# A change to a kernel

A Trainium2 kernel in raw Bass. Each change is traced through the code before it is run; then its result is given, and at the end why.

## The inputs

From the reference program:

~~~python
D_MODEL = 1024
BATCH = 1
SEQ = 256
DEPTH = 1
A_HEAD_DIM = 64
A_HEADS = D_MODEL // A_HEAD_DIM
A_GROUP_SIZE = 4
A_KV_HEADS = A_HEADS // A_GROUP_SIZE
A_WIDTH = A_HEADS * A_HEAD_DIM
A_KV_WIDTH = A_KV_HEADS * A_HEAD_DIM
CMP_BLOCK = 32
CMP_STRIDE = 16
SEL_BLOCK = 64
N_SELECT = 16
WINDOW = 512
Q_BLOCK = 128
FORCE_SCORE = 1.0e4
POOL_WINDOWS = (2, 4, 8, 16)
B_WIDTH = D_MODEL
POOL_GROUP = B_WIDTH // len(POOL_WINDOWS)
HG_EXPAND = 128
C_WIDTH = D_MODEL
HG_HEADS = C_WIDTH // HG_EXPAND
HG_VDIM = C_WIDTH // HG_HEADS
HG_CHUNK = 64
N_BRANCH = 3
BRANCH_WIDTH = D_MODEL
NORM_EPS = 1e-6
SPLIT_SIZES = (
    A_WIDTH,
    A_KV_WIDTH, A_KV_WIDTH,
    A_KV_WIDTH, A_KV_WIDTH,
    A_KV_WIDTH, A_KV_WIDTH,
    3 * A_HEADS,
    A_WIDTH,
    B_WIDTH, B_WIDTH,
    C_WIDTH, C_WIDTH, C_WIDTH, C_WIDTH,
    N_BRANCH * D_MODEL,
)
SPLIT_POINTS = tuple(int(v) for v in np.cumsum(SPLIT_SIZES)[:-1])
N_IN = int(sum(SPLIT_SIZES))
_drawn_inputs = setup_inputs
def setup_inputs(seed: int = 0) -> dict:
    key = jax.random.key(seed)
    ks = jax.random.split(key, 14)
    def nrm(k, shape, s):
        return jax.random.normal(k, shape, jnp.float32) * s
    return {
        'x': nrm(ks[0], (BATCH, SEQ, D_MODEL), 1.0),
        'pre_norm': 1.0 + nrm(ks[1], (DEPTH, D_MODEL), 0.05),
        'w_in': nrm(ks[2], (DEPTH, D_MODEL, N_IN), D_MODEL ** -0.5),
        'cmp_pe_k': nrm(ks[3], (DEPTH, CMP_BLOCK, A_HEAD_DIM), 0.1),
        'cmp_pe_v': nrm(ks[4], (DEPTH, CMP_BLOCK, A_HEAD_DIM), 0.1),
        'cmp_w_k': nrm(ks[5], (DEPTH, CMP_BLOCK, A_HEAD_DIM, A_HEAD_DIM), (CMP_BLOCK * A_HEAD_DIM) ** -0.5),
        'cmp_w_v': nrm(ks[6], (DEPTH, CMP_BLOCK, A_HEAD_DIM, A_HEAD_DIM), (CMP_BLOCK * A_HEAD_DIM) ** -0.5),
        'pool_w': nrm(ks[7], (DEPTH, len(POOL_WINDOWS), POOL_GROUP, POOL_GROUP), POOL_GROUP ** -0.5),
        'pool_scale': 1.0 + nrm(ks[8], (DEPTH, B_WIDTH), 0.1),
        'hgrn_lb_logits': nrm(ks[9], (DEPTH, C_WIDTH), 1.0),
        'hgrn_norm': 1.0 + nrm(ks[10], (DEPTH, C_WIDTH), 0.05),
        'w_branch': nrm(ks[11], (DEPTH, N_BRANCH, BRANCH_WIDTH, D_MODEL), BRANCH_WIDTH ** -0.5),
        'w_out': nrm(ks[12], (DEPTH, D_MODEL, D_MODEL), D_MODEL ** -0.5),
        'post_norm': 1.0 + nrm(ks[13], (DEPTH, D_MODEL), 0.05),
    }
def setup_inputs(seed=0):
    import zlib
    import numpy as np
    out = dict(_drawn_inputs(seed))
    spreads = {}
    factors = {}
    for name, (base, spread) in spreads.items():
        noise = np.random.default_rng([zlib.crc32(name.encode()), seed]).standard_normal(out[name].shape)
        drawn = base * np.exp(spread * noise) if base else spread * noise
        out[name] = __import__('jax').numpy.asarray(drawn.astype(out[name].dtype))
    for name, factor in factors.items():
        out[name] = (out[name] * factor).astype(out[name].dtype)
    return out
~~~

## The kernel

This version passes the check below. Parts that the changes do not touch are left out, as marked.

~~~python
from contextlib import ExitStack
import concourse.bass as bass
from concourse import mybir
F32 = mybir.dt.float32
F32R = mybir.dt.float32r
BF16 = mybir.dt.bfloat16
ALU = mybir.AluOpType
ACT = mybir.ActivationFunctionType
AX_X = mybir.AxisListType.X
P = 128
D = 1024
T = 256
KC = D // P
TT = T // P
SLAB = 256
HEADS, HEAD, GROUPS = 16, 64, 4
HPG = HEADS // GROUPS
CB, CS = 32, 16
NCMP = (T - CB) // CS + 1
CROWS = GROUPS * NCMP + 1
SCALE = HEAD ** -0.5
HG = 8
EPS = 1e-6
WINDOWS = (2, 4, 8, 16)
RADIX = (16, 4)
STEPS = ((0, 3, 1), (3, 2, 2), (5, 1, 3))
C_Q, C_KC, C_VC, C_KS, C_VS, C_KW, C_VW = 0, 1024, 1280, 1536, 1792, 2048, 2304
C_GATE, C_ASILU, C_BV, C_BSILU = 2560, 2608, 3632, 4656
C_HQ, C_HF, C_HI, C_CSILU, C_MERGE = 5680, 6704, 7728, 8752, 9776
GATES = 3 * HEADS
WIDE = SLAB + GATES
HALF_K = KC // 2
PAIR = 2 * SLAB
K_MASK, K_BLOCK, K_ID, K_ONE = 0, 384, 512, 640
K_CMASK, K_VALID, K_COUNT = 768, 798, 800
K_ROWS, K_ALL = 864, 868
K_CAUSAL = K_ALL
K_SEL = K_CAUSAL + P
K_COLS = K_SEL + GROUPS * P
V_PRE, V_LB, V_HN, V_PS, V_PEK, V_PEV = 0, 8, 16, 24, 32, 64
V_ALL = 96
# ... lines 42 to 57 left out
SLABS = plan_slabs()
NS = len(SLABS)
FIRST_A, FIRST_B = 4, 5
WHERE = {(s[0], s[1]) + tuple(s[4:]): i for i, s in enumerate(SLABS)}
TWO_BANKS = {"vwk": (0, WIDE), "vw": (1, WIDE), "hvk": (0, PAIR), "hv": (1, PAIR), "mk": (0, PAIR), "merge": (1, PAIR),
             "bk": (0, PAIR), "branch": (1, PAIR), "outk": (0, PAIR), "out": (1, PAIR)}
TOKEN_MAJOR = ("vs",) + tuple(TWO_BANKS)
SPLIT = ("hv", "merge", "branch", "out")
BY_ACT = ("f", "hq", "hv", "vs", "vw", "bv", "kc", "vc", "q", "ks", "kw", "silu", "merge", "out")
BY_DVE = ("ks", "kw", "q", "silu", "branch", "out")
ACT_READS = [sum(1 + (x[0] in SPLIT) for x in SLABS[:i + 1] if x[0] in BY_ACT) for i in range(NS)]
DVE_READS = [sum(1 + (x[0] in SPLIT) for x in SLABS[:i + 1] if x[0] in BY_DVE) for i in range(NS)]
HALVES = [sum(x[0] in SPLIT for x in SLABS[:i + 1]) for i in range(NS)]
U0 = 9
LN_AT = (1, 4, 4, 4)
SCAN_AT = (2, 5, 6, 8)
MUL_AT = (7, 10, 11, 14, 15, 18, 19, 22)
RSTD_AT = (15, 19, 22, 26)
NORM_AT = (16, 20, 23, 27)
CK, CV, CX, SC, TURN = 27, 28, 29, 31, 34
H0 = 32
G0 = 36
NU = HG * TT
WARM = 18
def trunk(nc, x, small, consts, w_in, cmp_w, pool_w, w_branch, w_out, post_norm, out):
    ctx = ExitStack()
    with ctx:
        def sb(name, shape, dt=F32):
            return ctx.enter_context(nc.sbuf_tensor(name, shape, dt))
        def sem(name):
            return ctx.enter_context(nc.semaphore(name))
        ps = ctx.enter_context(nc.psum_tensor("ps", [P, 8, 512], F32))
        ps_flat = ps[:].rearrange("p a b -> p (a b)")
        W = sb("W", [P, 3, KC, SLAB])
        WH = sb("WH", [P, 3, KC, SLAB], F32R)
        WL = sb("WL", [P, 2, KC, SLAB], F32R)
# ... lines 94 to 97 left out
        with nc.sbuf_tensor("QS1", [P, 8, T], F32R) as QS1, nc.sbuf_tensor("skip", [P, 4, 2048], F32), \
                nc.sbuf_tensor("QS0", [P, 8, T], F32R) as QS0, nc.sbuf_tensor("KS", [P, 2, GROUPS, 2, T], F32R) as KS:
            pass
        R = sb("R", [P, 8, 2048])
        OC = sb("OC", [P, HG, T])
        PM = sb("PM", [P, 2, 640])
        PT1 = sb("PT1", [P, 768])
        CP = sb("CP", [P, 2048])
        BR = sb("BR", [P, 2, 512])
        VV = sb("VV", [P, 2, TT, SLAB])
        CVD = sb("CVD", [P, 4, GROUPS * HEAD])
        CKS = sb("CKS", [P, 2, GROUPS, 16], F32R)
        TG = sb("TG", [P, 2, 512])
        K = sb("K", [P, K_ALL])
        V = sb("V", [P, V_ALL])
        MB = sb("MB", [P, P])
        GT = sb("GT", [P, TT, GATES])
        st = sb("st", [P, 176])
        HK = R[:, 0, :].rearrange("p (h t) -> p h t", h=HG)
        HA = R[:, 1, :].rearrange("p (h t) -> p h t", h=HG)
        HQ = R[:, 2, :].rearrange("p (h t) -> p h t", h=HG)
        HV = R[:, 3, :].rearrange("p (i n) -> p i n", i=TT)
        DEC = [R[:, 4 + 2 * b:6 + 2 * b, :].rearrange("p a n -> p (a n)") for b in range(2)]
        TOP = [CVD[:, 2 * b:2 * b + 2, :] for b in range(2)]
        HALF = [d[:, 0:512].rearrange("p (h t) -> p h t", h=2) for d in DEC]
        OWN = [[d[:, 512 + 1280 * r:1024 + 1280 * r].rearrange("p (h t) -> p h t", h=2) for r in range(2)] for d in DEC]
        REACH = [[d[:, 1024 + 1280 * r:1792 + 1280 * r].rearrange("p (h t) -> p h t", h=2) for r in range(2)]
                 for d in DEC]
        SMALL_K = [d[:, 3072:3584].rearrange("p (h t) -> p h t", h=2) for d in DEC]
        SMALL_Q = [d[:, 3584:4096].rearrange("p (h t) -> p h t", h=2) for d in DEC]
        xin = R[:, 4, :].rearrange("p (i n) -> p i n", i=TT)
        sq = R[:, 5, :].rearrange("p (i n) -> p i n", i=TT)
        causal = R[:, 6, 0:P]
        QS = [QS0, QS1]
        BV = HA
        RHO = BR[:, 0, :].rearrange("p (a n) -> p a n", a=4)
        PP = R[:, 2, 0:1536].rearrange("p (a n) -> p a n", a=2)
        M = R[:, 3, :].rearrange("p (i n) -> p i n", i=TT)
        WC = R[:, 4, :].rearrange("p (a j e) -> p a j e", a=2, e=HEAD)
        SEL = R[:, 3, 0:GROUPS * P]
        OA = R[:, 4, :].rearrange("p (c t) -> p c t", c=KC)
        PW = OC[:].rearrange("p h t -> p (h t)").rearrange("p (g k n) -> p g k n", g=4, k=2)
        MX = BV
        WA = R[:, 3, 1024:1536].rearrange("p (c t) -> p c t", c=2)
        WB = R[:, 3, 1536:2048].rearrange("p (c t) -> p c t", c=2)
        XR = R[:, 0, :].rearrange("p (i n) -> p i n", i=TT)
        POST = R[:, 1, 0:D]
        Y = R[:, 4, :].rearrange("p (i n) -> p i n", i=TT)
        OUT = R[:, 6, :].rearrange("p (i n) -> p i n", i=TT)
        SQ = TG[:, 0, :].rearrange("p (e t) -> p e t", e=2)
        RS = TG[:, 1, :].rearrange("p (e t) -> p e t", e=2)
        PTS = [PM[:].rearrange("p a b -> p (a b)")[:, 0:768], PT1[:]]
        U = PM[:].rearrange("p a b -> p (a b)")[:, 768:1280]
        XB = CP[:, 0:2 * CS * CROWS].rearrange("p (v j n) -> p v j n", v=2, n=CROWS)
        CSB = R[0:CROWS, 2, 1536:1536 + HEAD]
        CKF = CP[64:128, 1536:1536 + GROUPS * NCMP].rearrange("p (g c) -> p g c", g=GROUPS)
        st_cb = st[64:128, 172:173]
        SM = CP[:, 1024:1504].rearrange("p (i h c) -> p i h c", i=TT, h=HEADS)
        PC = CP[:, 0:1024].rearrange("p (i h c) -> p i h c", i=TT, h=HEADS)
        PCT = CP[:, 1024:2048].rearrange("p (g t) -> p g t", g=GROUPS)
        ident = K[:, K_ID:K_ID + P]
        ones = K[:, K_ONE:K_ONE + P]
        st_x, st_r = st[:, 0:2], st[:, 2:4]
        st_lb = st[:, 8:48].rearrange("p (a h) -> p a h", a=5)
        st_hn, st_ps = st[:, 48:56], st[:, 56:64]
        st_eps = st[:, 64:65]
        st_nb = st[:, 66:74].rearrange("p (a n) -> p a n", a=2)
        st_sum = st[:, 74:82].rearrange("p (a n) -> p a n", a=2)
        st_w = st[:, 82:90].rearrange("p (a n) -> p a n", a=2)
        st_mx, st_cs = st[:, 90:122], st[:, 122:154]
        st_o = st[:, 154:162].rearrange("p (i n) -> p i n", i=TT)
        st_t, st_q = st[:, 162:164], st[:, 164:166]
        st_t4 = st[:, 166:170]
        s_zero = sem("zeros_ready")
        s_small, s_consts, s_xr, s_post = sem("small_in"), sem("consts_in"), sem("xr_in"), sem("post_in")
        s_x = [sem(f"x_in{i}") for i in range(TT)]
        s_first, s_hi0a, s_hi0b = sem("first_half_in"), sem("first_hi_act"), sem("first_hi_dve")
        s_lo0, s_lo0p = sem("first_lo"), sem("first_lo_pool")
        s_lbe, s_root, s_last, s_osq = sem("lb_exp"), sem("out_root"), sem("last_product"), sem("last_squares")
        s_land = [sem(f"slab_in{i}") for i in range(3)]
        s_cw, s_sel = sem("cmp_w_in"), sem("spread_in")
        s_pw, s_out = sem("pool_w_in"), sem("out_done")
        s_xt, s_prod = sem("x_turned"), sem("slab_product")
        s_hp, s_hpv, s_hss = sem("hg_scores"), sem("hg_values"), sem("hg_squares")
        s_cpe, s_pos, s_ckf = sem("cmp_pe"), sem("cmp_positions"), sem("ck_full")
        s_as, s_at, s_apv = sem("at_scores"), sem("at_turned"), sem("at_values")
        s_pmix = sem("pool_mixed")
        s_hi, s_read_a, s_bhi = sem("w_hi"), sem("act_read"), sem("branch_hi")
        s_hx, s_ac = sem("x_hi"), sem("act_chain")
        s_ln, s_hexp, s_hsq, s_hrs = sem("hg_ln"), sem("hg_exp"), sem("hg_sq"), sem("hg_rstd")
        s_cexp, s_exp, s_apt, s_aoa = sem("cmp_exp"), sem("at_exp"), sem("at_pt_act"), sem("at_out")
        s_pct_a, s_gt = sem("pct_act"), sem("gates_tanh")
        s_mhi, s_mfin = sem("merged_hi"), sem("merged_done")
        s_lo, s_read_v, s_blo, s_mlo = sem("w_lo"), sem("dve_read"), sem("branch_lo"), sem("merged_lo")
        s_dc, s_init, s_lx, s_xn = sem("dve_chain"), sem("dve_init"), sem("x_lo"), sem("x_normed")
        s_fk, s_scan, s_hmul, s_hmask = sem("f_done"), sem("hg_scan"), sem("hg_mul"), sem("hg_masked")
        s_hoc, s_hn = sem("hg_out"), sem("hg_normed")
        s_ckh, s_ck, s_cv = sem("ck_hi"), sem("ck_lo"), sem("cv_out")
        s_csm, s_cpc, s_pct = sem("cmp_sm"), sem("cmp_probs"), sem("pct_dve")
        s_cvd, s_nb, s_aw, s_apv2 = sem("cvd_out"), sem("at_max"), sem("at_weight"), sem("at_pt_dve")
        s_br = sem("branch_out")
        s_px, s_gg = sem("pool_out"), sem("gates_done")
        s_half, s_mturn = sem("first_rows"), sem("merged_turned")
        s_fin, s_lbd, s_fin_ss = sem("final"), sem("lb_ready"), sem("out_squares")
        s_sub, s_scl, s_pool, s_madd = sem("hg_sub"), sem("at_scaled"), sem("pool_in"), sem("merged_add")
        s_pc = sem("pool_chain")
        def slab_source(s):
            kind, n, w, col = SLABS[s][:4]
            src = {"in": w_in[0], "out": w_out[0]}.get(w)
            if src is None:
                src = w_branch[0, w]
            if kind in TWO_BANKS:
                half, wide = TWO_BANKS[kind]
                return src[D // 2 * half:D // 2 * half + D // 2, col:col + wide].rearrange("(k p) n -> p k n", p=P)
            return src[:, col:col + SLAB].rearrange("(k p) n -> p k n", p=P)
        def slab_view(slot, s):
            if SLABS[s][0] in TWO_BANKS:
                wide = TWO_BANKS[SLABS[s][0]][1]
                return slot.rearrange("p k n -> p (k n)")[:, 0:HALF_K * wide].rearrange("p (k n) -> p k n", n=wide)
            return slot
        def bank(s):
            return ps[:, s % 2, :]
        def head(h):
            return h // 2, h % 2, h // HPG
        def queries(h, i):
            return QS[h // 8][:, h % 8, P * i:P * i + P]
        def rows(s, c):
            return ps[:, bank_of(s, c), :]
# ... lines 226 to 228 left out
        def query_halves(s):
            n = SLABS[s][1]
            q = QS[n // 2][:].rearrange("p (m e) t -> p m e t", e=2)[:, 2 * (n % 2):2 * (n % 2) + 2]
            b = bank(s).rearrange("p (m t) -> p m t", m=2)
            return [(b[64 * e:64 * e + 64], q[64 * e:64 * e + 64, :, e], q[64 - 64 * e:128 - 64 * e, :, e])
                    for e in range(2)]
        def key_halves(s, part):
            a = 0 if SLABS[s][0] == "ks" else 1
            k = KS[:, part, :, a].rearrange("p (m e) t -> p m e t", e=2)
            b = bank(s).rearrange("p (m t) -> p m t", m=2)
            return [(b[64 * e:64 * e + 64], k[64 * e:64 * e + 64, :, e], k[64 - 64 * e:128 - 64 * e, :, e])
                    for e in range(2)]
        block = ctx.enter_context(nc.Block())
        @block.sync
        def _(sp):
            def load_slab(s):
                if s >= 3:
                    sp.wait_ge(s_lo, s - 2)
                if s == 3:
                    sp.wait_ge(s_lo0p, 1)
                sp.dma_start(slab_view(W[:, s % 3], s), slab_source(s)).then_inc(s_land[s % 3], 16)
            for i in range(TT):
                sp.dma_start(xin[:, i, :], x[0, P * i:P * i + P, :]).then_inc(s_x[i], 16)
            src = slab_source(0)
            sp.dma_start(W[:, 0, 0:FIRST_A, :], src[:, 0:FIRST_A, :]).then_inc(s_first, 16)
            sp.dma_start(W[:, 0, FIRST_A:KC, :], src[:, FIRST_A:KC, :]).then_inc(s_land[0], 16)
            load_slab(1)
            load_slab(2)
            sp.dma_start(K[:, 0:K_ID], consts[:, 0:K_ID]).then_inc(s_consts, 16)
            sp.dma_start(K[:, K_CMASK:K_ALL], consts[:, K_CMASK:K_ALL]).then_inc(s_consts, 16)
            sp.dma_start(causal, consts[:, K_CAUSAL:K_CAUSAL + P]).then_inc(s_consts, 16)
            for s in range(NS):
                if s + 3 < NS:
                    load_slab(s + 3)
                if s == U0 + 11 + 3:
                    sp.wait_ge(s_hp, 12)
                    for a in range(2):
                        sp.dma_start(WC[:, a], cmp_w[a].rearrange("(j k) d e -> (k d) j e", k=2)).then_inc(s_cw, 16)
                if s == U0 + NU + 2:
                    sp.wait_ge(s_hpv, NU)
                    sp.dma_start(SEL[0:CROWS, :], consts[0:CROWS, K_SEL:K_SEL + GROUPS * P]).then_inc(s_sel, 16)
                if s == G0 - 2:
                    sp.wait_ge(s_br, 4)
                    for g in range(4):
                        sp.dma_start(PW[:, g], pool_w[0, g].rearrange("(k p) n -> p k n", p=P)).then_inc(s_pw, 16)
                if s == NS - 8:
                    sp.wait_ge(s_as, HEADS)
                    sp.wait_ge(s_br, 8)
                    sp.dma_start(XR, x[0].rearrange("(i p) n -> p i n", p=P)).then_inc(s_xr, 16)
                    sp.dma_start(POST, post_norm.to_broadcast((P, D))).then_inc(s_post, 16)
            for i in range(TT):
                for half in range(2):
                    n = slice(D // 2 * half, D // 2 * half + D // 2)
                    sp.wait_ge(s_fin, 2 * i + half + 1)
                    sp.dma_start(out[0, i * P:(i + 1) * P, n], OUT[:, i, n]).then_inc(s_out, 16)
            sp.wait_ge(s_out, 16 * 2 * TT)
        @block.gpsimd
        def _(pool):
            chain = [0]
            def link(ins):
                chain[0] += 1
                ins.then_inc(s_pc, 1)
                pool.wait_ge(s_pc, chain[0])
# ... lines 292 to 347 left out
            def scale_head(h):
                pool.wait_ge(s_aw, h + 1)
                w = st_w[:, h % 2]
                pp = PP[:, h % 2]
                for j in range(2):
                    pool.tensor_scalar(pp[:, 256 * j:256 * j + 256], pp[:, 256 * j:256 * j + 256],
                                       w[:, j:j + 1], None, ALU.mult)
                for j in range(2):
                    last = pool.tensor_scalar(pp[:, 512 + 128 * j:640 + 128 * j], pp[:, 512 + 128 * j:640 + 128 * j],
                                              w[:, 2 + j:3 + j], None, ALU.mult)
                last.then_inc(s_scl, 1)
            def add_merged(b, n):
                for c in range(2):
                    k = 4 * (2 - b) + 2 * n + c
                    pool.wait_ge(s_read_v, DVE_READS[WHERE[("branch", n, b)]] - 1 + c)
                    m = M[:, c, PAIR * n:PAIR * n + PAIR]
                    if b < 2:
                        pool.wait_ge(s_madd, k - 3)
                        pool.tensor_tensor(m, m, BR[:, c, :], ALU.add).then_inc(s_madd, 1)
                    else:
                        pool.tensor_copy(m, BR[:, c, :]).then_inc(s_madd, 1)
# ... lines 369 to 376 left out
        def _(act):
            chain = [0]
            def link(ins):
                chain[0] += 1
                ins.then_inc(s_ac, 1)
                act.wait_ge(s_ac, chain[0])
            def hi(s):
                act.wait_ge(s_land[s % 3], 16 * (s // 3 + 1))
                if s >= 3:
                    act.wait_ge(s_prod, s - 2)
                act.activation(slab_view(WH[:, s % 3], s), slab_view(W[:, s % 3], s), ACT.Copy).then_inc(s_hi, 1)
            def mix(s):
# ... lines 389 to 395 left out
                for p in range(4):
                    if s == U0 - 3 + 4 * p:
# ... lines 398 to 400 left out
                        for e in range(2):
                            act.activation(TOP[p % 2][:, e, 0:P], HK[:, 2 * p + e, 0:P], ACT.Exp,
                                           bias=HA[:, 2 * p + e, P - 1:P])
                        act.activation(DEC[p % 2], DEC[p % 2], ACT.Exp).then_inc(s_hexp, 1)
                for h in range(HG):
                    if s == U0 + 2 + 2 * h:
# ... lines 407 to 410 left out
                for p in range(HG // 2):
                    if s == RSTD_AT[p]:
# ... lines 413 to 416 left out
                        link(act.activation(rs, ps[:, 7, :], ACT.Ln, scale=1.0 / P, bias=st_eps))
                        act.activation(rs, rs, ACT.Exp, scale=-0.5).then_inc(s_hrs, 1)
                if s == CX - 1:
                    act.wait_ge(s_read_a, ACT_READS[WHERE[("vw", 0)]])
                    act.activation(GT[:], GT[:], ACT.Tanh, scale=0.5).then_inc(s_gt, 1)
                if s == CK:
                    act.wait_ge(s_ckf, 1)
# ... lines 424 to 443 left out
                if 0 <= h < HEADS and h % 2:
                    act.wait_ge(s_apv, h // 2 + 1)
                    act.activation(OA[:, h // 2, :], ps[:, 6, 0:T], ACT.Copy, scale=0.5).then_inc(s_aoa, 1)
                h = s - H0
                if 0 <= h < HEADS:
                    act.wait_ge(s_nb, h + 1)
                    if h >= 2:
                        act.wait_ge(s_at, h - 1)
                    pp, nb, sm = PP[:, h % 2], st_nb[:, h % 2], st_sum[:, h % 2]
                    for j in range(2):
                        act.activation(pp[:, 256 * j:256 * j + 256], ps[:, 2, 256 * j:256 * j + 256], ACT.Exp,
                                       bias=nb[:, j:j + 1], scale=SCALE, accum_out=sm[:, j:j + 1])
                    for j in range(2):
                        last = act.activation(pp[:, 512 + 128 * j:640 + 128 * j], ps[:, 3, 256 * j + 128:256 * j + 256],
                                              ACT.Exp, bias=nb[:, 2 + j:3 + j], scale=SCALE,
                                              accum_out=sm[:, 2 + j:3 + j])
                    last.then_inc(s_exp, 1)
                if s == SC + 1:
                    act.wait_ge(s_csm, 1)
                    sm = SM.rearrange("p i h c -> p (i h c)")
                    act.activation(sm, sm, ACT.Exp).then_inc(s_cexp, 1)
                if s >= 1 and SLABS[s - 1][0] == "silu":
                    n, b = SLABS[s - 1][1], SLABS[s - 1][4]
                    k = 4 * (2 - b) + n
                    act.wait_ge(s_br, k + 1)
                    if b < 2:
                        act.wait_ge(s_prod, WHERE[("branch", 1, b + 1)] + 1)
                    act.activation(bH[:, 2 * n:2 * n + 2, :].rearrange("p c t -> p (c t)"), BR[:, k % 2, :],
                                   ACT.Copy).then_inc(s_bhi, 1)
                for m in range(2):
                    if s == TURN_AT[m]:
                        act.wait_ge(s_mturn, m + 1)
                        act.wait_ge(s_prod, WHERE[("merge", 1, 0)] + 1)
                        for n in (2 * m, 2 * m + 1):
                            act.activation(hH[:, 2 * n:2 * n + 2, :].rearrange("p c t -> p (c t)"), ps[:, 4 + n, :],
                                           ACT.Copy, scale=0.5).then_inc(s_mhi, 1)
            def read(s):
                kind, n = SLABS[s][:2]
                if kind not in BY_ACT:
                    return
                if kind in SPLIT:
                    for c in range(2):
# ... lines 486 to 488 left out
                        if c:
                            act.wait_ge(s_prod, s + 1)
                        else:
                            act.wait_ge(s_half, HALVES[s])
                        if kind == "hv":
                            act.activation(HV[:, c, PAIR * n:PAIR * n + PAIR], rows(s, c), ACT.Copy).then_inc(s_read_a, 1)
                        elif kind == "merge":
                            act.activation(TG[:, c, :], rows(s, c), ACT.Tanh, scale=0.5).then_inc(s_read_a, 1)
                        else:
                            if c == 0:
                                act.activation(st_q[:, 0:1], st_eps, ACT.Sqrt)
                            act.activation(PP[:, c, 0:PAIR], rows(s, c), ACT.Square,
                                           accum_out=st_o[:, c, 0:1]).then_inc(s_read_a, 1)
                    return
                act.wait_ge(s_prod, s + 1)
# ... lines 504 to 542 left out
                elif kind == "silu":
# ... lines 544 to 547 left out
                    elif SLABS[s][4] < 2:
                        act.wait_ge(s_read_v, DVE_READS[WHERE[("branch", 1, SLABS[s][4] + 1)]] - 1 + tslot(s))
                    act.activation(TG[:, tslot(s), :], bank(s), ACT.Tanh, scale=0.5).then_inc(s_read_a, 1)
            act.dma_start(K[:, K_ID:K_CMASK], consts[:, K_ID:K_CMASK]).then_inc(s_small, 16)
            act.dma_start(V[:], small).then_inc(s_small, 16)
            act.wait_ge(s_init, 1)
            act.activation(st_q[:, 0:1], st_eps, ACT.Sqrt)
            for i in range(TT):
                act.wait_ge(s_x[i], 16)
                link(act.activation(sq[:, i, :], xin[:, i, :], ACT.Square, accum_out=st_x[:, i:i + 1]))
                act.activation(st_t[:, i:i + 1], st_x[:, i:i + 1], ACT.Sqrt, scale=1.0 / D,
                               bias=st_eps).then_inc(s_hx, 1)
            act.wait_ge(s_first, 16)
            act.activation(WH[:, 0, 0:FIRST_A, :], W[:, 0, 0:FIRST_A, :], ACT.Copy).then_inc(s_hi0a, 1)
            act.wait_ge(s_small, 32)
            for c in range(KC):
                act.wait_ge(s_xt, c // 2 + 1)
                act.activation(hH[:, c, :], ps[:, 2 + c // 2, 256 * (c % 2):256 * (c % 2) + 256], ACT.Copy,
                               scale=V[:, V_PRE + c:V_PRE + c + 1]).then_inc(s_hx, 1)
            hi(1)
            act.wait_ge(s_lbd, 1)
            act.activation(st_lb[:, 1], st_lb[:, 0], ACT.Exp).then_inc(s_lbe, 1)
            hi(2)
            for s in range(NS - 1):
                mix(s)
                read(s)
                if s + 3 < NS:
                    hi(s + 3)
            act.wait_ge(s_read_a, ACT_READS[NS - 2])
            for i in range(TT):
                act.wait_ge(s_last, i + 1)
                act.activation(PP[:, i, 0:PAIR], rows(NS - 1, i), ACT.Square, accum_out=st_o[:, i, 1:2]).then_inc(s_osq, 1)
                act.wait_ge(s_fin_ss, i + 1)
                act.activation(st_q[:, i:i + 1], st_t[:, i:i + 1], ACT.Sqrt, scale=1.0 / D,
                               bias=st_eps).then_inc(s_root, 1)
        @block.vector
        def _(dve):
            chain = [0]
            def link(ins):
                chain[0] += 1
                ins.then_inc(s_dc, 1)
                dve.wait_ge(s_dc, chain[0])
            def lo(s):
                dve.wait_ge(s_hi, s)
                if s >= 2:
                    dve.wait_ge(s_prod, s - 1)
                dve.tensor_tensor(slab_view(WL[:, s % 2], s), slab_view(W[:, s % 3], s), slab_view(WH[:, s % 3], s),
                                  ALU.subtract).then_inc(s_lo, 1)
            def forget(p):
                dve.wait_ge(s_read_a, ACT_READS[WHERE[("f", p)]])
                for h in range(2 * p, 2 * p + 2):
                    last = dve.tensor_scalar(OC[:, h, :], OC[:, h, :], st_lb[:, 4, h:h + 1], st_lb[:, 3, h:h + 1],
                                             ALU.mult, ALU.add)
                link(last)
                link(dve.tensor_scalar(HK[:, 2 * p:2 * p + 2, :], OC[:, 2 * p:2 * p + 2, :], 1.0, -1e-30,
                                       ALU.subtract, ALU.min))
                dve.tensor_scalar(OC[:, 2 * p:2 * p + 2, :], OC[:, 2 * p:2 * p + 2, :], 1e-18, None,
                                  ALU.max).then_inc(s_fk, 1)
            def multiply(s):
                for h in range(HG):
                    if s == MUL_AT[h]:
                        dve.wait_ge(s_hexp, h // 2 + 1)
                        dve.wait_ge(s_read_a, ACT_READS[WHERE[("hq", h // 2)]])
                        e, hp = h // 2 % 2, h % 2
                        for b, to in ((128, TOP), (64, HALF)):
                            ev = to[e][:, hp].rearrange("p (n w) -> p n w", w=2 * b)
                            qv = HQ[:, h].rearrange("p (n w) -> p n w", w=2 * b)
                            dve.tensor_tensor(ev[:, :, b:2 * b], ev[:, :, b:2 * b], qv[:, :, b:2 * b], ALU.mult)
                        for r, b in enumerate(RADIX):
                            qv = HQ[:, h].rearrange("p (n j w) -> p n j w", j=4, w=b)
                            ev = REACH[e][r][:, hp].rearrange("p (n j w) -> p n j w", j=6, w=b)
                            for at, count, far in STEPS:
                                dve.tensor_tensor(ev[:, :, at:at + count], ev[:, :, at:at + count], qv[:, :, far:4],
                                                  ALU.mult)
                        sq_ = SMALL_Q[e][:, hp]
                        dve.tensor_tensor(sq_, sq_, HQ[:, h], ALU.mult).then_inc(s_hmul, 1)
            def mix(s):
                if s in SCAN_AT:
                    p = SCAN_AT.index(s)
                    dve.wait_ge(s_ln, p + 1)
                    for h in range(2 * p, 2 * p + 2):
                        for i in range(TT):
                            last = dve.tensor_tensor_scan(HA[:, h, i * P:(i + 1) * P], ones,
                                                          OC[:, h, i * P:(i + 1) * P], 0.0, ALU.mult, ALU.add)
                    link(last)
                    dve.tensor_tensor(HK[:, 2 * p:2 * p + 2], HK[:, 2 * p:2 * p + 2], HA[:, 2 * p:2 * p + 2], ALU.subtract)
                    dve.scalar_tensor_tensor(
                        out=RHO[:, p], in0=OC[:, 2 * p:2 * p + 2, :].rearrange("p h (n w) -> p (h n) w", w=4)[:, :, 2],
                        scalar=0.5, in1=HA[:, 2 * p:2 * p + 2, :].rearrange("p h (n w) -> p (h n) w", w=4)[:, :, 1],
                        op0=ALU.mult, op1=ALU.add).then_inc(s_scan, 1)
                if 1 <= s <= 4:
                    forget(s - 1)
                for h in range(HG):
                    if s == NORM_AT[h // 2]:
                        dve.wait_ge(s_hrs, h // 2 + 1)
                        dve.wait_ge(s_hoc, h + 1)
                        dve.scalar_tensor_tensor(out=OC[:, h, :], in0=OC[:, h, :], scalar=st_hn[:, h:h + 1], in1=RS[:, h % 2],
                                                 op0=ALU.mult, op1=ALU.mult).then_inc(s_hn, 1)
                if s == CK:
                    dve.wait_ge(s_cpe, 2)
                    dve.tensor_copy(CSB, ps[0:CROWS, 6, 0:HEAD]).then_inc(s_cv, 1)
                    link(dve.tensor_copy(st_cb, ck_all[:, CROWS - 1:CROWS]))
                    dve.tensor_scalar(CKF, ck_out, st_cb, None, ALU.add).then_inc(s_ckf, 1)
                if s == CK + 1:
                    dve.wait_ge(s_ckh, 1)
# ... lines 653 to 656 left out
                if s == SC:
                    link(dve.memset(PC.rearrange("p i h c -> p (i h c)"), 0.0))
                    dve.wait_ge(s_gt, 1)
                    dve.tensor_scalar(GT[:], GT[:], 1.0, 0.5, ALU.add, ALU.mult).then_inc(s_gg, 1)
                if s == TURN:
                    dve.wait_ge(s_cpe, 5)
# ... lines 663 to 685 left out
            def early(s):
# ... lines 687 to 711 left out
                if 0 <= h < HEADS:
# ... lines 713 to 716 left out
                    link(dve.tensor_reduce(st_t4[:, 2:4], diagonal[:, 2:4], AX_X, ALU.max))
                    dve.tensor_scalar(st_nb[:, h % 2], st_t4, -SCALE, None, ALU.mult).then_inc(s_nb, 1)
                if s == SC + 1:
                    dve.wait_ge(s_cpe, 4)
# ... lines 721 to 734 left out
                    mxv = st_mx.rearrange("p (h c) -> p h c", c=1)
                    dve.tensor_tensor(smf, smf, mxv.to_broadcast((P, 32, NCMP)), ALU.subtract).then_inc(s_csm, 1)
                if s == SC + 2:
                    dve.wait_ge(s_cexp, 1)
                    dve.wait_ge(s_gg, 1)
                    smf = SM.rearrange("p i h c -> p (i h) c")
# ... lines 741 to 753 left out
            def late(s):
                h = s - H0
                if 0 <= h < HEADS:
                    dve.wait_ge(s_exp, h + 1)
                    if h >= 2:
                        dve.wait_ge(s_scl, h - 1)
                    w = st_w[:, h % 2]
                    link(dve.tensor_scalar(w, st_sum[:, h % 2], 1e-30, None, ALU.max))
                    link(dve.reciprocal(w, w))
                    dve.tensor_tensor(w[:, 0:2], w[:, 0:2], GT[:, 1, 3 * h + 1:3 * h + 3], ALU.mult)
                    dve.tensor_tensor(w[:, 2:4], w[:, 2:4], GT[:, 0, 3 * h + 1:3 * h + 3], ALU.mult)\
                        .then_inc(s_aw, 1)
            def read(s):
                kind, n = SLABS[s][:2]
                if kind not in BY_DVE:
                    return
                if kind in SPLIT:
                    for c in range(2):
                        if c:
                            dve.wait_ge(s_prod, s + 1)
                        else:
                            dve.wait_ge(s_half, HALVES[s])
                        if kind == "branch":
                            merge_rows(s, n, SLABS[s][4], c)
                        else:
                            dve.wait_ge(s_read_a, ACT_READS[s] - 1 + c)
                            dve.wait_ge(s_post, 16)
                            dve.tensor_tensor(Y[:, c, PAIR * n:PAIR * n + PAIR], rows(s, c),
                                              POST[:, PAIR * n:PAIR * n + PAIR], ALU.mult).then_inc(s_read_v, 1)
                    return
                dve.wait_ge(s_prod, s + 1)
                dve.wait_ge(s_read_a, ACT_READS[s])
                b = bank(s)
                if kind == "q":
                    for src, own, other in query_halves(s):
                        last = dve.tensor_tensor(other, src, own, ALU.subtract)
                elif kind in ("ks", "kw"):
                    for (src, own, other), (_, hi_own, _) in zip(key_halves(s, 1), key_halves(s, 0)):
                        dve.tensor_tensor(own, src, hi_own, ALU.subtract)
                        last = dve.tensor_tensor(other, src, hi_own, ALU.subtract)
                elif kind == "silu":
                    br = SLABS[s][4]
                    k = 4 * (2 - br) + n
                    dve.scalar_tensor_tensor(out=U, in0=TG[:, tslot(s), :], scalar=1.0, in1=b, op0=ALU.add,
                                             op1=ALU.mult).then_inc(s_read_v, 1)
                    dve.wait_ge(s_read_v, DVE_READS[s])
                    src = (OA, MX, OC)[br][:, 2 * n:2 * n + 2, :].rearrange("p c t -> p (c t)")
                    if br == 0:
                        dve.wait_ge(s_aoa, HG)
                    if br == 1:
                        dve.wait_ge(s_px, 4)
                    if br < 2 and n < 2:
                        dve.wait_ge(s_madd, 4 * (2 - br))
                    if k >= 2:
                        dve.wait_ge(s_bhi, k - 1)
                    dve.tensor_tensor(BR[:, k % 2, :], src, U, ALU.mult).then_inc(s_br, 1)
                    return
                last.then_inc(s_read_v, 1)
            def merge_rows(s, n, br, c):
                k = 4 * (2 - br) + 2 * n + c
                dve.wait_ge(s_read_a, ACT_READS[WHERE[("merge", n, br)]] - 1 + c)
                if k >= 2:
                    dve.wait_ge(s_madd, min(k - 1, 8))
                dve.scalar_tensor_tensor(out=BR[:, c, :], in0=TG[:, c, :], scalar=1.0, in1=rows(s, c), op0=ALU.add,
                                         op1=ALU.mult).then_inc(s_read_v, 1)
                if br == 0:
                    dve.wait_ge(s_read_v, DVE_READS[s] - 1 + c)
                    dve.wait_ge(s_madd, 8)
                    m = M[:, c, PAIR * n:PAIR * n + PAIR]
                    dve.tensor_tensor(m, m, BR[:, c, :], ALU.add).then_inc(s_mfin, 1)
            dve.memset(PM[:, :, 0:P], 0.0).then_inc(s_zero, 1)
            dve.memset(st_eps, EPS).then_inc(s_init, 1)
            dve.memset(CKS[:, :, :, NCMP:16].bitcast(F32), 0.0)
            for i, n in ((0, D), (1, D // 2), (1, D)):
# ... lines 828 to 830 left out
                part = xin[:, i, (D // 2 if i and n == D else 0):n]
                dve.tensor_scalar(part, part, st_r[:, i:i + 1], None, ALU.mult).then_inc(s_xn, 1)
            dve.wait_ge(s_hi0a, 1)
            dve.tensor_tensor(WL[:, 0, 0:FIRST_A, :], W[:, 0, 0:FIRST_A, :], WH[:, 0, 0:FIRST_A, :],
# ... lines 835 to 844 left out
            dve.tensor_tensor(WL[:, 0, FIRST_A:FIRST_B, :], W[:, 0, FIRST_A:FIRST_B, :], WH[:, 0, FIRST_A:FIRST_B, :],
                              ALU.subtract).then_inc(s_lo, 1)
            dve.tensor_tensor(st_lb[:, 0], V[:, V_LB:V_LB + 8], V[:, V_LB:V_LB + 8], ALU.subtract).then_inc(s_lbd, 1)
            lo(1)
            dve.wait_ge(s_lbe, 1)
            link(dve.reciprocal(st_lb[:, 2], st_lb[:, 1]))
            link(dve.tensor_tensor(st_lb[:, 2], st_lb[:, 2], st_lb[:, 1], ALU.mult))
            link(dve.tensor_tensor(st_lb[:, 3], st_lb[:, 2], st_lb[:, 2], ALU.subtract))
            link(dve.tensor_scalar(st_lb[:, 4], st_lb[:, 3], -1.0, 1.0, ALU.mult, ALU.add))
            for v in range(2):
                for k in range(2):
                    h = slice(64 * k, 64 * k + 64)
                    pos = V[h, V_PEK + CB * v:V_PEK + CB * v + CB].rearrange("p (j k) -> p k j", k=2)
                    last = dve.tensor_copy(XB[h, v, :, CROWS - 1], pos[:, k])
            last.then_inc(s_pos, 1)
            dve.tensor_copy(st_hn, V[:, V_HN:V_HN + 8])
            link(dve.tensor_scalar(st_ps, V[:, V_PS:V_PS + 8], 0.5, None, ALU.mult))
            link(dve.tensor_scalar(st_hn, st_hn, 0.5, None, ALU.mult))
            dve.wait_ge(s_consts, 48)
            dve.tensor_copy(MB[:], causal)
            for s in range(NS - 1):
                early(s)
                multiply(s)
                ahead = s in LO_AHEAD
                if mixing(s - 1) and s - 1 not in LO_AHEAD:
                    lo(s + 1)
                mix(s)
                if ahead:
                    lo(s + 2)
                read(s)
                if s + 2 < NS and not mixing(s) and not ahead:
                    lo(s + 2)
                late(s)
            dve.wait_ge(s_xr, 16)
            n = slice(PAIR, D)
            for i in range(TT):
                dve.wait_ge(s_osq, i + 1)
                dve.tensor_reduce(st_t[:, i:i + 1], st_o[:, i:i + 1, 0:2], AX_X, ALU.add).then_inc(s_fin_ss, 1)
                link(dve.tensor_tensor(Y[:, i, n], rows(NS - 1, i), POST[:, n], ALU.mult))
                dve.wait_ge(s_root, i + 1)
                link(dve.reciprocal(st_r[:, i:i + 1], st_q[:, i:i + 1]))
                for half in range(2):
                    c = slice(D // 2 * half, D // 2 * half + D // 2)
                    dve.scalar_tensor_tensor(out=OUT[:, i, c], in0=Y[:, i, c], scalar=st_r[:, i:i + 1],
                                             in1=XR[:, i, c], op0=ALU.mult, op1=ALU.add).then_inc(s_fin, 1)
        @block.tensor
        def _(pe):
            def compressed_scores(i, h):
                o = ps[:, 7 - i, 32 * h:32 * h + 32].rearrange("p (b c) -> p b c", b=2)
                return pe.matmul(o, queries(h, i), CKS[:, :, h // HPG, :], start=(h == 0), stop=(h == HEADS - 1))
            def bank_read(s, c):
                if s < 2 or SLABS[s][0] in TWO_BANKS and TWO_BANKS[SLABS[s][0]][0]:
                    return
                r, rc = BANK_BEFORE[s][c]
                if r is None:
                    return
                part = 1 - rc if SLABS[r][0] in SPLIT else 0
                if SLABS[r][0] in BY_ACT:
                    pe.wait_ge(s_read_a, ACT_READS[r] - part)
                if SLABS[r][0] in BY_DVE:
                    pe.wait_ge(s_read_v, DVE_READS[r] - part)
# ... lines 906 to 988 left out
            def compress():
                pe.wait_ge(s_cw, 32)
                pe.wait_ge(s_read_a, ACT_READS[WHERE[("vc", 0)]])
                pe.wait_ge(s_pos, 1)
                pe.wait_ge(s_hoc, HG)
                for j in range(CB // 2):
                    keys, values = (XB[:, a, j] for a in range(2))
                    end = dict(start=(j == 0), stop=(j == CB // 2 - 1))
                    mk = pe.matmul(ck_all, WC[:, 0, j, :], keys, **end)
                    mv = pe.matmul(ps[0:CROWS, 6, 0:HEAD], values, WC[:, 1, j, :], **end)
                mk.then_inc(s_cpe, 1)
                mv.then_inc(s_cpe, 1)
            def mix(s):
                if 0 <= s - U0 < NU:
                    hg_scores(s - U0)
                if 0 <= s - U0 - 1 < NU:
                    hg_values(s - U0 - 1)
                for p in range(HG // 2):
                    if s == U0 + 5 + 4 * p:
                        pe.wait_ge(s_hsq, 2 * p + 2)
                        if p:
                            pe.wait_ge(s_hrs, p)
                        pe.matmul(ps[:, 7, :], ones, SQ.rearrange("p e t -> p (e t)"), start=True,
                                  stop=True).then_inc(s_hss, 1)
                for m in range(2):
                    if s == TURN_AT[m]:
                        pe.wait_ge(s_mfin, 2 * m + 2)
                        for j in range(4):
                            k = 4 * m + j
                            for i in range(TT):
                                mm = pe.transpose(ps[:, 4 + k // 2, 256 * (k % 2) + P * i:256 * (k % 2) + P * i + P],
                                                  M[:, i, P * k:P * k + P], ident)
                        mm.then_inc(s_mturn, 1)
                if s == CK:
                    compress()
                if s == CX:
                    pe.wait_ge(s_cv, 1)
                    pe.wait_ge(s_sel, 16)
                    for g in range(GROUPS):
                        mm = pe.matmul(ps[:, 6, HEAD * g:HEAD * g + HEAD], SEL[0:CROWS, P * g:P * g + P],
                                       CSB, start=(g == 0), stop=(g == GROUPS - 1))
                    mm.then_inc(s_cpe, 1)
                if s == TURN:
                    pe.wait_ge(s_cpc, 1)
                    pe.wait_ge(s_cvd, 1)
                    for g in range(GROUPS):
                        for i in range(TT):
                            mm = pe.transpose(ps[:, 6 + g // 2, 256 * (g % 2) + P * i:256 * (g % 2) + P * i + P],
                                              PC[:, i, 4 * g:4 * g + 4, :].rearrange("p h c -> p (h c)"), ident)
                    mm.then_inc(s_cpe, 1)
                if 0 <= s - H0 - 3 < HEADS and (s - H0 - 3) % 2:
                    at_values((s - H0 - 3) // 2)
                if 0 <= s - H0 - 2 < HEADS:
                    at_turn(s - H0 - 2)
                if 0 <= s - H0 < HEADS:
                    at_scores(s - H0)
                g = s - G0
                if 0 <= g < 4:
                    pe.wait_ge(s_pool, g + 1)
                    pe.wait_ge(s_pw, 64)
                    if g == 0:
                        pe.wait_ge(s_pct, 1)
                    else:
                        pe.wait_ge(s_px, g)
                    for c in range(2):
                        for k in range(2):
                            mm = pe.matmul(ps[:, 7, 256 * c:256 * c + 256], PW[:, g, k, P * c:P * c + P],
                                           BV[:, 2 * g + k, :], start=(k == 0), stop=(k == 1))
                    mm.then_inc(s_pmix, 1)
# ... lines 1058 to 1070 left out
            def at_turn(h):
                pe.wait_ge(s_scl, h + 1)
                if h:
                    pe.wait_ge(s_apt, h)
                    pe.wait_ge(s_apv2, h)
                pp = PP[:, h % 2]
                o = ps_flat[:, 512 * 4:512 * 4 + 768]
                for a in range(2):
                    pe.transpose(o[:, 384 * a:384 * a + 128], pp[:, 512 + 128 * a:640 + 128 * a], ident)
                    pe.transpose(o[:, 384 * a + 128:384 * a + 256], pp[:, 256 * a:256 * a + 128], ident)
                    mm = pe.transpose(o[:, 384 * a + 256:384 * a + 384], pp[:, 256 * a + 128:256 * a + 256], ident)
                mm.then_inc(s_at, 1)
# ... lines 1083 to 1091 left out
                def steps(h):
                    g = h // HPG
                    d = slice(HEAD * g, HEAD * g + HEAD)
                    pt = PTS[h % 2]
                    out = [(0, CVD[:, h % HPG, d], PCT[:, g, :])]
                    for a in range(2):
                        out += [(0, VV[:, a, 0, d], pt[:, 384 * a:384 * a + 256]),
                                (P, VV[:, a, 1, d], pt[:, 384 * a + 256:384 * a + 384])]
                    return out
# ... lines 1101 to 1140 left out
def mixing(s):
    return U0 <= s < U0 + NU or H0 <= s < H0 + HEADS
LO_AHEAD = tuple(WHERE[key] for key in (("q", 2), ("ks", 0), ("kw", 0)))
TURN_AT = (WHERE[("bk", 1, 0)], WHERE[("outk", 1)])
def bank_of(s, c):
    kind, n = SLABS[s][:2]
    if kind not in TWO_BANKS:
        return s % 2
    if kind in ("hvk", "hv", "vwk", "vw"):
        return c
    if kind in ("mk", "merge") and SLABS[s][4] == 0 or kind in ("outk", "out") and n == 0:
        return 2 + c
    return 1 - c
def bank_before(s, c):
    for r in range(s - 1, -1, -1):
        for rc in range(2 if SLABS[r][0] in TWO_BANKS else 1):
            if bank_of(r, rc) == bank_of(s, c):
                return r, rc
    return None, 0
BANK_BEFORE = [[bank_before(s, c) for c in range(2)] for s in range(NS)]
def tslot(s):
    return s % 2
# ... lines 1163 to 1192 left out
def kernel(x, pre_norm, w_in, cmp_pe_k, cmp_pe_v, cmp_w_k, cmp_w_v, pool_w, pool_scale,
# ... lines 1194 to 1197 left out
    def by_partition(v):
        return np.asarray(v).reshape(KC, P).T
    def twice(pe):
        t = np.asarray(pe)[0].T
        return np.concatenate([t, t], axis=0)
# ... lines 1203 to 1213 left out
    args = [nc.dram_tensor(n, a.shape, mybir.dt.from_np(a.dtype), kind="ExternalInput").ap()
            for n, a in arrays.items()]
    out = nc.dram_tensor("out", (1, T, D), F32, kind="ExternalOutput").ap()
# ... lines 1217 to 1220 left out
~~~

## The check

Each version is built for the chip and then run in the instruction-level simulator with its race detector on. The run must end, and the outputs must be finite and agree with the reference within bounds. A version can fail by a data race, a semaphore race, a deadlock, NaN or inf, wrong values, a read of memory that it has not written, or a refusal by the build. The simulator fills memory that was never written with NaN and refuses most reads of bytes that still belong to an earlier tile.

## Change 1, to the kernel above

~~~diff
--- before.py
+++ after.py
@@ -78,7 +78,7 @@
 H0 = 32
 G0 = 36
 NU = HG * TT
-WARM = 18
+WARM = 16
 def trunk(nc, x, small, consts, w_in, cmp_w, pool_w, w_branch, w_out, post_norm, out):
     ctx = ExitStack()
     with ctx:
@@ -168,6 +168,7 @@
         st_o = st[:, 154:162].rearrange("p (i n) -> p i n", i=TT)
         st_t, st_q = st[:, 162:164], st[:, 164:166]
         st_t4 = st[:, 166:170]
+        st_b = st[:, 170:172]
         s_zero = sem("zeros_ready")
         s_small, s_consts, s_xr, s_post = sem("small_in"), sem("consts_in"), sem("xr_in"), sem("post_in")
         s_x = [sem(f"x_in{i}") for i in range(TT)]
@@ -198,7 +199,7 @@
         s_br = sem("branch_out")
         s_px, s_gg = sem("pool_out"), sem("gates_done")
         s_half, s_mturn = sem("first_rows"), sem("merged_turned")
-        s_fin, s_lbd, s_fin_ss = sem("final"), sem("lb_ready"), sem("out_squares")
+        s_fin, s_lbd, s_rest = sem("final"), sem("lb_ready"), sem("out_rest")
         s_sub, s_scl, s_pool, s_madd = sem("hg_sub"), sem("at_scaled"), sem("pool_in"), sem("merged_add")
         s_pc = sem("pool_chain")
         def slab_source(s):
@@ -458,10 +459,6 @@
                                               ACT.Exp, bias=nb[:, 2 + j:3 + j], scale=SCALE,
                                               accum_out=sm[:, 2 + j:3 + j])
                     last.then_inc(s_exp, 1)
-                if s == SC + 1:
-                    act.wait_ge(s_csm, 1)
-                    sm = SM.rearrange("p i h c -> p (i h c)")
-                    act.activation(sm, sm, ACT.Exp).then_inc(s_cexp, 1)
                 if s >= 1 and SLABS[s - 1][0] == "silu":
                     n, b = SLABS[s - 1][1], SLABS[s - 1][4]
                     k = 4 * (2 - b) + n
@@ -492,6 +489,8 @@
                             act.wait_ge(s_half, HALVES[s])
                         if kind == "hv":
                             act.activation(HV[:, c, PAIR * n:PAIR * n + PAIR], rows(s, c), ACT.Copy).then_inc(s_read_a, 1)
+                            if c == 0:
+                                hi(s + 2)
                         elif kind == "merge":
                             act.activation(TG[:, c, :], rows(s, c), ACT.Tanh, scale=0.5).then_inc(s_read_a, 1)
                         else:
@@ -571,15 +570,20 @@
             for s in range(NS - 1):
                 mix(s)
                 read(s)
-                if s + 3 < NS:
+                if s == SC + 1:
+                    act.wait_ge(s_csm, 1)
+                    sm = SM.rearrange("p i h c -> p (i h c)")
+                    act.activation(sm, sm, ACT.Exp).then_inc(s_cexp, 1)
+                if s + 3 < NS and SLABS[s][0] != "hvk":
                     hi(s + 3)
             act.wait_ge(s_read_a, ACT_READS[NS - 2])
             for i in range(TT):
                 act.wait_ge(s_last, i + 1)
                 act.activation(PP[:, i, 0:PAIR], rows(NS - 1, i), ACT.Square, accum_out=st_o[:, i, 1:2]).then_inc(s_osq, 1)
-                act.wait_ge(s_fin_ss, i + 1)
-                act.activation(st_q[:, i:i + 1], st_t[:, i:i + 1], ACT.Sqrt, scale=1.0 / D,
-                               bias=st_eps).then_inc(s_root, 1)
+                act.wait_ge(s_osq, i + 1)
+                act.wait_ge(s_rest, i + 1)
+                act.activation(st_q[:, i:i + 1], st_o[:, i, 1:2], ACT.Sqrt, scale=1.0 / D,
+                               bias=st_b[:, i:i + 1]).then_inc(s_root, 1)
         @block.vector
         def _(dve):
             chain = [0]
@@ -637,6 +641,16 @@
                         op0=ALU.mult, op1=ALU.add).then_inc(s_scan, 1)
                 if 1 <= s <= 4:
                     forget(s - 1)
+                if s == 10:
+                    for v in range(2):
+                        for k in range(2):
+                            h = slice(64 * k, 64 * k + 64)
+                            pos = V[h, V_PEK + CB * v:V_PEK + CB * v + CB].rearrange("p (j k) -> p k j", k=2)
+                            last = dve.tensor_copy(XB[h, v, :, CROWS - 1], pos[:, k])
+                    last.then_inc(s_pos, 1)
+                    dve.tensor_copy(st_hn, V[:, V_HN:V_HN + 8])
+                    link(dve.tensor_scalar(st_ps, V[:, V_PS:V_PS + 8], 0.5, None, ALU.mult))
+                    link(dve.tensor_scalar(st_hn, st_hn, 0.5, None, ALU.mult))
                 for h in range(HG):
                     if s == NORM_AT[h // 2]:
                         dve.wait_ge(s_hrs, h // 2 + 1)
@@ -780,6 +794,8 @@
                             dve.wait_ge(s_post, 16)
                             dve.tensor_tensor(Y[:, c, PAIR * n:PAIR * n + PAIR], rows(s, c),
                                               POST[:, PAIR * n:PAIR * n + PAIR], ALU.mult).then_inc(s_read_v, 1)
+                            dve.tensor_scalar(st_b[:, c:c + 1], st_o[:, c, 0:1], 1.0 / D, EPS, ALU.mult,
+                                              ALU.add).then_inc(s_rest, 1)
                     return
                 dve.wait_ge(s_prod, s + 1)
                 dve.wait_ge(s_read_a, ACT_READS[s])
@@ -851,15 +867,6 @@
             link(dve.tensor_tensor(st_lb[:, 2], st_lb[:, 2], st_lb[:, 1], ALU.mult))
             link(dve.tensor_tensor(st_lb[:, 3], st_lb[:, 2], st_lb[:, 2], ALU.subtract))
             link(dve.tensor_scalar(st_lb[:, 4], st_lb[:, 3], -1.0, 1.0, ALU.mult, ALU.add))
-            for v in range(2):
-                for k in range(2):
-                    h = slice(64 * k, 64 * k + 64)
-                    pos = V[h, V_PEK + CB * v:V_PEK + CB * v + CB].rearrange("p (j k) -> p k j", k=2)
-                    last = dve.tensor_copy(XB[h, v, :, CROWS - 1], pos[:, k])
-            last.then_inc(s_pos, 1)
-            dve.tensor_copy(st_hn, V[:, V_HN:V_HN + 8])
-            link(dve.tensor_scalar(st_ps, V[:, V_PS:V_PS + 8], 0.5, None, ALU.mult))
-            link(dve.tensor_scalar(st_hn, st_hn, 0.5, None, ALU.mult))
             dve.wait_ge(s_consts, 48)
             dve.tensor_copy(MB[:], causal)
             for s in range(NS - 1):
@@ -879,7 +886,6 @@
             n = slice(PAIR, D)
             for i in range(TT):
                 dve.wait_ge(s_osq, i + 1)
-                dve.tensor_reduce(st_t[:, i:i + 1], st_o[:, i:i + 1, 0:2], AX_X, ALU.add).then_inc(s_fin_ss, 1)
                 link(dve.tensor_tensor(Y[:, i, n], rows(NS - 1, i), POST[:, n], ALU.mult))
                 dve.wait_ge(s_root, i + 1)
                 link(dve.reciprocal(st_r[:, i:i + 1], st_q[:, i:i + 1]))
~~~

### Trace

1. Hunks, in order.
- `WARM` goes from 18 to 16; it is a constant used only in PE lines that are left out.
- `st_b = st[:, 170:172]` is new in the `st` tensor.
- Semaphore `s_fin_ss` is replaced by `s_rest`.
- The in-place Exp of `SM` leaves ACT `mix(SC + 1)`.
- ACT `read` of an `hv` slab calls `hi(s + 2)` after its first half.
- The ACT loop gains the `SM` Exp after `read(s)`, and skips `hi(s + 3)` on `hvk`.
- The ACT tail takes Sqrt from `st_o[:, i, 1:2]` with bias `st_b`, after waits on `s_osq` and `s_rest`.
- DVE `mix(10)` gets the `XB` position copies, `st_hn` and `st_ps`; the prologue loses them.
- DVE `read` of `out` writes `st_b` and increments `s_rest`.
- The DVE tail loses its `tensor_reduce`.

2. `WARM`. Its use lies in left-out lines. No printed count refers to 18 or 16, and the printed zero block `PM[:, :, 0:P]` is unchanged. Nothing printed depends on the number.

3. `st_b` placement. `st_t4` is 166:170, `st_b` is 170:172, `st_cb` is column 172 on partitions 64 to 127, and the tensor has 176 columns. No overlap among printed names, and no space is added.

4. `hi` order. Does any slab lose its high part or get it twice? Let `hvk` be t and `hv` be t+1. They share banks through `bank_of`, and `bank_read` returns without waiting for the second half, so no slab on the same banks may come between the two for the accumulation to hold. `plan_slabs` is left out, but that structure makes the pair likely adjacent. Iteration t-1 issues `hi(t+2)`, iteration t issues none, iteration t+1 issues `hi(t+3)` inside `read` and then `hi(t+4)` at its end. The sequence is unbroken, so the count in `dve.wait_ge(s_hi, s)` still means slab s.

5. Overwrite in `hi(t+3)`. It writes `WH[:, t % 3]`, last read by product t and by `lo(t)`. `hi` waits `s_prod >= t+1`, so product t is complete, and that product needed `lo(t)`. `W` is read after `s_land` reaches its value for slab t+3. Closed by the waits that travel inside `hi`.

6. Can that delay close a cycle? `hi(t+3)` follows ACT `mix(t+1)` and the wait `act.wait_ge(s_half, HALVES[s])` for product t+1.
   - Product t+1 needs `hi(t+1)` and `lo(t+1)`. `hi(t+1)` was issued in iteration t-2. `lo(t+1)` is issued by DVE no later than iteration t, and waits only on that `hi` and on product t-1.
   - DVE asks for `hi(t+3)` in `lo(t+3)`, at the end of iteration t+1 after `mix` and `read`, or in iteration t+2 if mixing. The `LO_AHEAD` slabs are q, ks, kw, not hv.
   - So DVE `mix(t+1)`, which may feed ACT `mix(t+1)`, does not stand behind `lo(t+3)`.
   - The load of slab t+3 waits `s_lo >= t+1`, that is `lo(0)` to `lo(t)`.
   
   No printed wait leads back. Lines 486 to 488 of the read and the product are left out.

7. Does the interleaved `hi` disturb `s_read_a`? The first `HV` copy increments it, `hi` increments only `s_hi`, and the second copy increments it again. The `ACT_READS` totals stay right, because `hv` still contributes two.

8. The `SM` Exp. SC + 1 is 32, equal to H0. DVE `early(32)` writes `SM` and increments `s_csm`. ACT iteration 32 now does the exponentials of head 0, then `read(32)`, then waits `s_csm` and does Exp. DVE consumes it at s = 33 behind `dve.wait_ge(s_cexp, 1)`. Data order is unchanged.

9. Could `read(32)` need DVE to go beyond `early(33)`? `read(32)` needs at most product 32 (`s_prod >= 33`). `lo(33)` is issued by DVE at the end of iteration 31, since `mixing(31)` is false (mixing runs 9 to 24 and from 32), or ahead of that; `lo(32)` comes earlier still. Product 32 therefore needs nothing behind `early(33)`. `lo(34)` follows `early(33)`, but belongs to product 34. Head 0 needs `s_nb >= 1` from an earlier DVE position, and `at_turn(0)` is at PE s = 34. The exact body of `read(32)` is partly left out; no cycle appears in printed lines.

10. Does anything overwrite `SM` during the small delay? `SM` is `CP[:, 1024:1504]`; its printed successor `PCT` (1024:2048) is filled after the transposes at TURN = 34, behind `s_cpc`, whose probabilities come from `SM` after `s_cexp`. Closed there.

11. `XB` position copies at DVE s = 10. CROWS is 4·15 + 1 = 61, so column 60 of each 61-element row is written; v·j·n gives 1952 of 2048 columns. The reader is PE `compress()` at CK = 27 behind `pe.wait_ge(s_pos, 1)`. DVE iteration 10 is well ahead, and no printed wait on `s_pos` is earlier. Could something else hold those bytes at s = 10? Formerly the column had to survive from the prologue to s = 27, so no writer in that interval may touch it. `V` is its own tensor, and DVE reads its `V_LB` part before the loop, behind the same input transfer. Ownership closes the move.

12. `st_hn` and `st_ps`. First use of `st_hn` is at `NORM_AT[0]` = 16, after 10 on the same engine. A Vector read-after-write is not safe without a wait, by the Trainium skill's VectorE page. The copy of `st_hn` is followed by `link(st_ps)` and then `link(st_hn * 0.5)`, each waiting on its own count; `chain[0]` grows at emission, so the values match the new order. `st_ps` serves the pool groups, from s = 36; that body is left out.

13. The new `st_b`. In `read`, `out` is the only non-branch kind of `SPLIT` in `BY_DVE`, and the loop stops at NS - 2, so only column slab n = 0 arrives. For c = 0: DVE waits `s_read_a >= ACT_READS[s] - 1`, meaning `st_o[:, 0, 0:1]` is complete, then writes `st_b[:, 0:1]` and `s_rest` = 1. For c = 1: the full count, then `s_rest` = 2. SBUF fp32 operands with two immediates are legal.

14. The tail. For i = 0 ACT waits `s_last >= 1`, squares into `st_o[:, 0, 1:2]`, increments `s_osq`, waits `s_osq >= 1` itself, waits `s_rest >= 1`, and takes Sqrt. For i = 1 all three are 2. An accumulator read back on the same engine needs a wait, and `act.wait_ge(s_osq, i + 1)` supplies it. The ACTIVATE form is func(scale·in + bias), so it gives sqrt(b/D + a/D + EPS), equal to the old sqrt((a+b)/D + EPS) up to rounding. EPS enters once. The bias is a legal [P, 1] operand.

15. Removed `tensor_reduce`. Both its increment and ACT's `s_fin_ss` wait are gone, and DVE still waits `s_osq` before reading `rows(NS - 1, i)`, so ACT's square of that bank is finished. Rows 0 and 1 of the last slab lie in banks 1 and 0, so ACT on row 1 beside DVE on row 0 does not collide. `s_root` still guards `st_q`. No cycle: `s_rest` was incremented before the DVE tail.

16. Weighing. No fault followed from the printed lines. The riskiest new access is Sqrt reading `st_o[:, i, 1:2]` and `st_b`, closed by `act.wait_ge(s_osq, i + 1)` and `act.wait_ge(s_rest, i + 1)`. The remaining doubt is a left-out wait around the moved `hi` or `SM` Exp. The forecast is a pass.

Verdict before the run: it passes the check (chance of passing: 90 in 100).

### Result

The version passed the check. It also gave the right result on a Trainium2 chip.

## Why change 1 passed

A near version failed with a data race:

~~~text
RaceCondition: Single-core race (core 0)
READ(R) without proper synchronization with prior op WRITE(R) which is Pool instruction #19, but this READ is only synchronized with Pool instructions through #18.
Prior Instruction I-236 :  PL TensorTensor wait:S[x_turned]>=4 out=[dt.float32@R_set+12288:[[16384, 128], [128, 4], [1, 64]]] in=[dt.float32@R_set+512:[[16384, 128], [128, 4], [1, 64]], dt.float32@R_set+2623:[[16384, 128], [128, 4], [0, 64]]] op=AluOpType.add 
Current Instruction I-1349 : DVE TensorCopy wait:S[dve_chain]>=34 out=[dt.float32@MB_set:[[128, 128], [1, 128]]] in=[dt.float32@R_set+12288:[[16384, 128], [1, 128]]] 
~~~

From that version to this one:

~~~diff
--- before.py
+++ after.py
@@ -652,5 +652,4 @@
                     link(dve.tensor_scalar(st_ps, V[:, V_PS:V_PS + 8], 0.5, None, ALU.mult))
                     link(dve.tensor_scalar(st_hn, st_hn, 0.5, None, ALU.mult))
-                    dve.tensor_copy(MB[:], causal)
                 for h in range(HG):
                     if s == NORM_AT[h // 2]:
@@ -870,4 +869,5 @@
             link(dve.tensor_scalar(st_lb[:, 4], st_lb[:, 3], -1.0, 1.0, ALU.mult, ALU.add))
             dve.wait_ge(s_consts, 48)
+            dve.tensor_copy(MB[:], causal)
             for s in range(NS - 1):
                 early(s)
~~~

The place most easily broken sits beside the moved block: `MB[:]` is copied from `causal`, and `causal = R[:, 6, 0:P]` is borrowed space. `DEC[1]` covers rows 6 and 7 of `R`, so `HALF[1]` starts on the same bytes. In this version `dve.tensor_copy(MB[:], causal)` stays before the slab loop, after `dve.wait_ge(s_consts, 48)`.

The near version put that copy into the `s == 10` block. Its message names Pool I-236, which writes `R_set+12288` (6 × 2048) in four runs of 64 at step 128, and DVE I-1349, which reads 128 columns there. The first run covers 64 of them. I-236's inputs are `HK` and `HA` of heads 2 and 3. DVE scans that pair at s = 5 and increments `s_scan` only afterwards, so the early copy precedes the data that this Pool write needs. Pool's wait on the scan is left out. At s = 10 the copy comes after, and the message says it is synchronized only through Pool #18 while the writer is #19. A wait would not restore the mask.

The items that did move read `V`, a tensor of its own, and precede s = 16 and s = 27. The code's aliasing decides this, confirmed by the message. This version passed on the chip; the near version there is not run.

The trace in hindsight. The forecast was right. Steps 11 and 12 decided the moved block: 61 rows and 1952 of 2048 columns recount, `compress()` waits on `s_pos`, and `st_hn` is first used at 16. Steps 13 to 15 close the new square root. The trace never examined the neighbouring `MB` copy, whose position the near version shows to be critical, and it named the square root as the riskiest access. Step 4's adjacency of `hvk` and `hv`, step 9's `read(32)`, step 10's fill of `PCT` and step 12's use of `st_ps` rested on left-out lines. The pass settles the doubts about the moved `hi` and `SM` Exp for the simulator and for the chip run.

To carry over. When setup work moves from before a loop into it, check for each operand whether its source bytes are aliased by a buffer that another engine fills earlier in that loop; a source in its own tensor is clear of this, a borrowed one such as `causal` may not move behind that fill. Check too that the result is still written before its first use.
